# A change to a kernel

A Trainium2 kernel in Tile. Each change is traced through the code before it is run; then its result is given, and at the end why.

## The inputs

From the reference program:

~~~python
D_MODEL = 1024
BATCH = 1
SEQ = 1024
DEPTH = 1
DEC_BATCH = 1
DEC_SEQ = 32
PAST_LEN = 128
CHUNK = 64
SSM_WIDTH = 256
SSM_GROUP = 16
SSM_GROUPS = SSM_WIDTH // SSM_GROUP
SSM_STATE = 64
SGU_WIDTH = 256
SGU_CHUNK = 128
SGU_GROUPS = 4
SGU_GROUP_DIM = SGU_WIDTH // SGU_GROUPS
SB_HEADS = 8
SB_HEAD_DIM = 64
SB_WIDTH = SB_HEADS * SB_HEAD_DIM
SB_BLOCK = 128
N_BRANCH = 3
FFN_HIDDEN = ((8 * D_MODEL + 3 * 256 - 1) // (3 * 256)) * 256
IN_WIDTH = SSM_WIDTH + 2 * SGU_WIDTH + 3 * SB_WIDTH + N_BRANCH * D_MODEL
IN_SPLITS = (SSM_WIDTH,
             SSM_WIDTH + SGU_WIDTH,
             SSM_WIDTH + 2 * SGU_WIDTH,
             SSM_WIDTH + 2 * SGU_WIDTH + SB_WIDTH,
             SSM_WIDTH + 2 * SGU_WIDTH + 2 * SB_WIDTH,
             SSM_WIDTH + 2 * SGU_WIDTH + 3 * SB_WIDTH)
EPS = 1e-6
kernel_name = "hybrid_stream_s5_gmlp_stickbreak_step"
~~~

The reference program's inputs, by name, type and shape:

~~~text
x_prompt: float32 [1, 1024, 1024]
x_sample: float32 [1, 32, 1024]
state_ssm_re: float32 [1, 1, 16, 64]
state_ssm_im: float32 [1, 1, 16, 64]
cache_sb_k: float32 [1, 1, 8, 128, 64]
cache_sb_v: float32 [1, 1, 8, 128, 64]
norm_mix: float32 [1, 1024]
w_in: float32 [1, 1024, 5376]
ssm_a_re: float32 [1, 16, 64]
ssm_a_im: float32 [1, 16, 64]
ssm_b_re: float32 [1, 16, 64, 16]
ssm_b_im: float32 [1, 16, 64, 16]
ssm_c_re: float32 [1, 16, 16, 64]
ssm_c_im: float32 [1, 16, 16, 64]
ssm_d: float32 [1, 256]
ssm_log_dt: float32 [1, 16]
ssm_w_glu: float32 [1, 256, 512]
sgu_norm: float32 [1, 256]
sgu_w: float32 [1, 4, 128, 128]
sgu_b: float32 [1, 4, 128]
w_branch_a: float32 [1, 256, 1024]
w_branch_b: float32 [1, 256, 1024]
w_branch_c: float32 [1, 512, 1024]
w_out: float32 [1, 1024, 1024]
norm_ffn: float32 [1, 1024]
w_gate_up: float32 [1, 1024, 5632]
w_down: float32 [1, 2816, 1024]
norm_final: float32 [1024]
~~~

## The kernel

This version passes the check below. Parts that the changes do not touch are left out, as marked.

~~~python
import math
from contextlib import ExitStack
import concourse.bass as bass
import concourse.tile as tile
from concourse import mybir
from concourse._compat import with_exitstack
from concourse.masks import make_identity
F32 = mybir.dt.float32
F32R = mybir.dt.float32r
BF16 = mybir.dt.bfloat16
I32 = mybir.dt.int32
AF = mybir.ActivationFunctionType
OP = mybir.AluOpType
TP, TS = 1024, 32
T = TP + TS
DM = 1024
KT = DM // 128
NA = 512
NB = T - NA
HALF = (NA, NB)
CHUNKS = ((0, 0, 512, 0), (1, 0, 272, 512), (1, 272, 272, 784))
BLOCKS = tuple((128 * b, 128, b // 4, 128 * (b % 4)) for b in range(8)) + ((1024, 32, 1, 512),)
NH = 8
FF = 2816
EPS = 1e-6
NP = 134
PI2 = 2.0 * math.pi
def dram_bcast(ap, n, off=0):
    return bass.AP(tensor=ap.tensor, offset=ap.offset + off, ap=[[0, 128], [1, n]])
def cmul(eng, t1, t2, dr, di, ar, ai, br, bi):
    eng.tensor_mul(t1, ar, br)
    eng.tensor_mul(t2, ai, bi)
    eng.tensor_sub(dr, t1, t2)
    eng.tensor_mul(t1, ar, bi)
    eng.tensor_mul(t2, ai, br)
    eng.tensor_add(di, t1, t2)
@with_exitstack
def trunk_kernel(ctx: ExitStack, tc: tile.TileContext,
# ... lines 39 to 45 left out
    v, g, s, pe, sp = nc.vector, nc.gpsimd, nc.scalar, nc.tensor, nc.sync
    PSUM, DRAM = bass.MemoryType.PSUM, bass.MemoryType.DRAM
    def pool(name, bufs=1, space=None):
        if space is DRAM:
            return tc.tile_pool(name=name, bufs=bufs, space=space)
        if space is not None:
            return tc.tile_pool(name=name, bufs=bufs, space=space, reuse_waits="tile")
        return tc.tile_pool(name=name, bufs=bufs, reuse_waits="tile")
    consts = ctx.enter_context(pool("consts"))
    dram = ctx.enter_context(pool("dram", 1, DRAM))
    ring = ctx.enter_context(pool("ring", 4))
    hx = ctx.enter_context(pool("hx", 4))
    xp, xs = x_prompt[0], x_sample[0]
    win = w_in[0].rearrange("(k p) c -> p k c", p=128)
    def x_rows(b):
        return xp[128 * b:128 * b + 128] if b < 8 else xs
    q_d = [dram.tile([2, 2, 64, T], F32, name=f"q_d{i}") for i in range(4)]
    k_d = [dram.tile([2, 2, 64, T], F32, name=f"k_d{i}") for i in range(4)]
    v_d = [dram.tile([TP, 256], F32, name=f"v_d{i}") for i in range(4)]
    vs_d = dram.tile([32, 512], F32, name="vs_d")
    us_d = dram.tile([256, 8, NP], F32, name="us_d")
    ys_d = dram.tile([256, 8, NP], F32, name="ys_d")
    AHEAD = (7, 0)
    LATER, SOONER = 4000, 1000
    sig_d = [[[dram.tile([128, HALF[h]], F32, name=f"sig_d{h}_{m}_{br}") for br in range(3)] for m in range(AHEAD[h])]
             for h in range(2)]
    y_d = [[dram.tile([2, 128, HALF[h]], F32, name=f"y_d{k}_{h}") for h in range(2)] for k in range(8)]
    ident = consts.tile([128, 128], F32, name="ident")
    make_identity(nc, ident)
    identb = consts.tile([128, 128], BF16, name="identb")
    v.tensor_copy(identb, ident)
    maskb = consts.tile([128, 128], BF16, name="maskb")
    v.memset(maskb, 0.0)
    g.affine_select(maskb, maskb, pattern=[[-1, 128]], base=0, channel_multiplier=1,
                    compare_op=OP.is_gt, fill=-1e30)
    def split_weights(src, hi=None, lo=None):
        wh = hi if hi is not None else ring.tile([128, 1024], F32R, name="wh")
        wl = lo if lo is not None else ring.tile([128, 1024], F32R, name="wl")
        raw = ring.tile([128, 1024], F32, name="raw", bufs=2)
        o = 0
        for a in src if isinstance(src, list) else [src]:
            if len(a.shape) == 3:
                n = a.shape[1] * a.shape[2]
                sp.dma_start(raw[:, o:o + n].rearrange("p (a b) -> p a b", b=a.shape[2]), a)
                o += n
            else:
                sp.dma_start(raw, a)
        s.activation(wh, raw, AF.Copy)
        g.tensor_sub(wl, raw, wh.bitcast(F32))
        return wh, wl
    def fm_unit(src, c0):
        return [a.rearrange("p (k c) -> p k c", c=128) for a in split_weights(src[:, :, c0:c0 + 128])]
    def tm_units(src, c0):
        us = [split_weights(src[:, 4 * i:4 * i + 4, c0:c0 + 256]) for i in range(2)]
        return [[a.rearrange("p (k c) -> p k c", c=256) for a in u] for u in us]
    def tm_sample(ps, xt2, us):
        for k in range(KT):
            for e in range(2):
                pe.matmul(ps, xt2[:, k, :], us[k // 4][e][:, k % 4], start=(k == 0 and e == 0), stop=(k == KT - 1 and e == 1))
    def add_pair(dst, ps, tmp):
        s.activation(tmp, ps[32:64], AF.Copy)
        v.tensor_add(dst, ps[0:32], tmp)
    def tm_dense(ps, xt, off, rows, us):
        for k in range(KT):
            mm3(ps, xt[0][:, k, off:off + rows], xt[1][:, k, off:off + rows],
                us[k // 4][0][:, k % 4], us[k // 4][1][:, k % 4], k == 0, k == KT - 1)
    def mm3(ps, ah, al, bh, bl, start, stop):
        pe.matmul(ps, ah, bh, start=start, stop=False)
        pe.matmul(ps, ah, bl, start=False, stop=False)
        pe.matmul(ps, al, bh, start=False, stop=stop)
    def fm_dense(ps, unit, xt, o, n, k0=0, nk=KT):
        for k in range(nk):
            mm3(ps, unit[0][:, k0 + k], unit[1][:, k0 + k], xt[0][:, k0 + k, o:o + n], xt[1][:, k0 + k, o:o + n],
                k == 0, k == nk - 1)
    def fm_steps(ps, unit, xt, o, n):
        for k in range(KT):
            mm3(ps, unit[0][:, k], unit[1][:, k], xt[0][:, k, o:o + n], xt[1][:, k, o:o + n], k == 0, k == KT - 1)
            yield 3 * n / 2400.0
    def rstd_of(wk, ss, rows, more=EPS):
        m = wk.tile([128, 4], F32, name="rs_m", bufs=2)
# ... lines 126 to 136 left out
    def rms_rstd(wk, src, rows):
        ss = wk.tile([128, 1], F32, name="rs_ss", bufs=2)
        junk = wk.tile([128, 1024], F32, name="junk", bufs=1)
        s.activation(junk[0:rows], src, AF.Square, scale=1.0 / 32, accum_out=ss[0:rows])
        return rstd_of(wk, ss[0:rows], rows)
    def norm_T(wk, psp, tag, src, dst, gb, rows, hl, off, pair=None):
        r = rms_rstd(wk, src, rows)
        v.scalar_tensor_tensor(dst, src, r, gb[0:rows], op0=OP.mult, op1=OP.mult)
        for q in range(2):
            pt = psp.tile([128, 512], F32, name="ptn", tag=tag, bufs=2)
            for e in range(4):
                k = 4 * q + e
                pe.transpose(pt[:, 128 * e:128 * e + rows], dst[:, 128 * k:128 * k + 128], ident[0:rows, 0:rows])
            pv = pt.rearrange("p (a b) -> p a b", b=128)[:, :, 0:rows]
            hi = hl[0][:, 4 * q:4 * q + 4, off:off + rows]
            s.activation(hi, pv, AF.Copy)
            lo = hl[1][:, 4 * q:4 * q + 4, off:off + rows]
            v.tensor_sub(lo, pv, hi.bitcast(F32))
            if pair is not None:
                g.tensor_copy(pair[:, 4 * q:4 * q + 4, 0:32], hi.bitcast(F32))
                g.tensor_copy(pair[:, 4 * q:4 * q + 4, 32:64], lo.bitcast(F32))
    def half_tile(p, name, tag, dt=F32R):
        return p.tile([128, 8, NB], dt, name=name, tag=tag)
    xn = [(half_tile(hx, f"xnh{h}", "hx"), half_tile(hx, f"xnl{h}", "hx")) for h in range(2)]
    with ExitStack() as ph1:
        ps1 = ph1.enter_context(pool("ps1", 2, PSUM))
        qk = ph1.enter_context(pool("qk", 1))
        kk = ph1.enter_context(pool("kk", 1))
        sam = ph1.enter_context(pool("sam", 1))
        def ps_tile(tag):
            return ps1.tile([128, 512], F32, name="p_" + tag, tag=tag)
        QS = sam.tile([128, 4, 128], F32, name="QS")
        KS = sam.tile([128, 4, 160], F32, name="KS")
        xn2 = sam.tile([128, 8, 64], F32R, name="xn2")
        g.memset(QS, 0.0)
        v_units = []
        with pool("p0", 1) as p0:
            gmix = p0.tile([128, 1024], F32, name="gmix")
            for b in (0, 1, 2, 3, 4, 5, 8, 6, 7):
                t0, rows, h, off = BLOCKS[b]
                xt = p0.tile([128, 1024], F32, name="xt", bufs=3)
                sp.dma_start(xt[0:rows], x_rows(b))
                if b == 0:
                    sp.dma_start(gmix, dram_bcast(norm_mix, 1024))
                if b < 2:
                    v_units.append(tm_units(win, 1792 + 256 * b))
                xg = p0.tile([128, 1024], F32, name="xg", bufs=2)
                norm_T(p0, ps1, "t", xt[0:rows], xg[0:rows], gmix, rows, xn[h], off, xn2 if b == 8 else None)
        def v_dense(wk):
            us = v_units
            for b, hc in [(b, hc) for b in range(6) for hc in range(2)] + [(b, hc) for hc in range(2) for b in (8, 6, 7)]:
                t0, rows, h, off = BLOCKS[b]
                if b == 8:
                    ps = ps_tile("d")[0:64, 0:256]
                    tm_sample(ps, xn2, us[hc])
                    vs = wk.tile([32, 256], F32, name="v32", bufs=2)
                    add_pair(vs, ps, vs)
                    sp.dma_start(sb_v_s[0, 0, 4 * hc:4 * hc + 4].rearrange("h t d -> t h d"),
                                 vs.rearrange("t (h d) -> t h d", d=64))
                    sp.dma_start(vs_d[:, 256 * hc:256 * hc + 256], vs)
                    continue
                ps = ps_tile("d")[0:rows, 0:256]
                tm_dense(ps, xn[h], off, rows, us[hc])
                tc.cur_priority -= SOONER
                v32 = wk.tile([128, 256], F32, name="v32", bufs=2)
                s.activation(v32, ps, AF.Copy)
                sp.dma_start(sb_v_p[0, 0, 4 * hc:4 * hc + 4, t0:t0 + 128].rearrange("h t d -> t h d"),
                             v32.rearrange("t (h d) -> t h d", d=64))
                vc = wk.tile([128, 4, 128], F32R, name="vc", bufs=2)
                v4 = v32.rearrange("p (h d) -> p h d", d=64)
                for e in range(2):
                    o = 64 * e
                    hi = vc[:, e::2, o:o + 64]
                    s.activation(hi, v4[:, e::2, :], AF.Copy)
                    v.tensor_sub(vc[:, e::2, 64 - o:128 - o], v4[:, e::2, :], hi.bitcast(F32))
                for i in range(2):
                    sp.dma_start(v_d[2 * hc + i][t0:t0 + 128, :],
                                 vc[:, 2 * i:2 * i + 2].rearrange("p a b -> p (a b)").bitcast(F32))
                tc.cur_priority += SOONER
        def qk_dense(wk, hp):
            k32 = kk.tile([128, T], F32, name="k32", bufs=1)
            def k_out(q):
                pt = ps_tile("av")
                if q == 4:
                    pe.transpose(pt[0:32, 0:128], k32[:, TP:T], ident)
                    kts = kk.tile([32, 128], F32, name="kts", tag="kt", bufs=3)
                    s.activation(kts, pt[0:32, 0:128], AF.Copy)
                    sp.dma_start(sb_k_s[0, 0, 2 * hp:2 * hp + 2].rearrange("h t d -> t h d"),
                                 kts.rearrange("t (h d) -> t h d", d=64))
                    return
                for e in range(2):
                    b = 2 * q + e
                    pe.transpose(pt[:, 128 * e:128 * e + 128], k32[:, 128 * b:128 * b + 128], ident)
                kt = kk.tile([128, 2, 128], F32, name="kt", bufs=3)
                s.activation(kt, pt[:, 0:256].rearrange("p (a b) -> p a b", b=128), AF.Copy)
                for h2 in range(2):
                    sp.dma_start(sb_k_p[0, 0, 2 * hp + h2, 256 * q:256 * q + 256].rearrange("(b t) d -> t b d", t=128),
                                 kt[:, :, 64 * h2:64 * h2 + 64])
            rest = []
            for which in (1, 0):
                unit = fm_unit(win, 768 + 512 * which + 128 * hp)
                dst = (q_d, k_d)[which][hp]
                for h, o, n, t0 in CHUNKS:
                    ps = ps_tile("d")[:, 0:n]
                    for i, c in enumerate(fm_steps(ps, unit, xn[h], o, n)):
                        yield c
                        if i in (3, 7) and rest and not which:
                            k_out(rest.pop(0))
                            yield 0.22
                    tc.cur_priority -= SOONER
                    qe = wk.tile([128, 2, 512], F32R, name="qe", bufs=2)
                    s.activation(qe[:, 0, 0:n], ps, AF.Copy)
                    full = k32[:, t0:t0 + n] if which else ps
                    if which:
                        s.activation(full, ps, AF.Copy)
                    v.tensor_sub(qe[:, 1, 0:n], full, qe[:, 0, 0:n].bitcast(F32))
                    for h2 in range(2):
                        sp.dma_start(dst[h2].rearrange("l d t -> d l t")[:, :, t0:t0 + n],
                                     qe[64 * h2:64 * h2 + 64, :, 0:n].bitcast(F32))
                    tc.cur_priority += SOONER
                    if not which and t0 + n == T:
                        for h2 in range(2):
                            r = slice(64 * h2, 64 * h2 + 64)
                            c = 32 * hp
                            v.tensor_copy(QS[r, hp, c:c + 32], full[r, n - 32:n])
                if which:
                    v.tensor_copy(KS[:, hp, 128:160], k32[:, TP:T])
                    rest = list(range(5))
        def sgu_consts(wk):
            WT = wk.tile([128, 4, 128], F32, name="WT")
            BB = wk.tile([128, 2, 128], F32, name="BB")
            gs = wk.tile([128, 256], F32, name="gs")
            sp.dma_start(gs, dram_bcast(sgu_norm, 256))
            sp.dma_start(WT, sgu_w[0].rearrange("g t s -> t g s"))
            for h2 in range(2):
                sp.dma_start(BB[64 * h2:64 * h2 + 64],
                             bass.AP(tensor=sgu_b.tensor, offset=sgu_b.offset + 128 * h2, ap=[[0, 64], [256, 2], [1, 128]]))
            return WT, BB, gs
        def sgu(wk, WT, BB, gs):
# ... lines 276 to 281 left out
            VN = wk.tile([128, 9, 256], F32, name="VN")
            us = tm_units(win, 512)
            for b, (t0, rows, h, off) in enumerate(BLOCKS):
                st = wk.tile([128, 2], F32, name="st", bufs=2)
                sm, ss = st[0:rows, 0:1], st[0:rows, 1:2]
                vb = wk.tile([128, 256], F32, name="vb", bufs=2)
                if b == 8:
                    ps = ps_tile("d")[0:64, 0:256]
                    tm_sample(ps, xn2, us)
                    add_pair(vb[0:32], ps, wk.tile([32, 256], F32, name="jk", bufs=1))
# ... lines 292 to 298 left out
                jk = wk.tile([128, 256], F32, name="jk", bufs=1)
# ... lines 300 to 304 left out
            for ft in range(2):
                UB = wk.tile([128, T], F32, name="UB", bufs=1)
# ... lines 307 to 311 left out
                for q in range(3):
# ... lines 313 to 323 left out
                    yt = wk.tile([128, 512], F32, name="yt", bufs=2)
# ... lines 325 to 330 left out
                    yo = wk.tile([128, 2, 512], F32R, name="yo", bufs=2)
# ... lines 332 to 336 left out
        def s5_setup(pl, keep):
            rows = pl.tile([128, 128], F32, name="rows")
# ... lines 339 to 341 left out
            lt = pl.tile([40, 2], F32, name="lt")
# ... lines 343 to 346 left out
            sm = pl.tile([128, 46, 8], F32, name="sm")
            s0 = keep.tile([128, 2, 8], F32, name="s0")
# ... lines 349 to 352 left out
            def new():
                cnt[0] += 1
                return sm[:, cnt[0] - 1, :]
            dt, t, mag, ang, k, r, x2, sn, cs = [new() for _ in range(9)]
            ex = [new() for _ in range(3)]
            def exp(dst, src):
                kf, rr, ki = ex
                v.tensor_scalar(rr, src, 88.0, -87.0, op0=OP.min, op1=OP.max)
# ... lines 361 to 402 left out
            def renorm(xr, xi):
                v.tensor_mul(t1, xr, xr)
                v.tensor_mul(t2, xi, xi)
                v.tensor_add(t1, t1, t2)
                v.tensor_scalar(t1, t1, -0.5, 1.5, op0=OP.mult, op1=OP.add)
                v.tensor_mul(xr, xr, t1)
                v.tensor_mul(xi, xi, t1)
            renorm(cs, sn)
            Pr = pl.tile([128, 8, 9], F32, name="Pr")
            Pi = pl.tile([128, 8, 9], F32, name="Pi")
# ... lines 413 to 416 left out
            te = pl.tile([128, 2, 8, 64], F32, name="te")
            def double(xr, xi, w):
                br, bi = [a[:, :, w:w + 1].to_broadcast([128, 8, w]) for a in (xr, xi)]
                cmul(v, te[:, 0, :, 0:w], te[:, 1, :, 0:w], xr[:, :, w + 1:2 * w + 1], xi[:, :, w + 1:2 * w + 1],
                     xr[:, :, 1:w + 1], xi[:, :, 1:w + 1], br, bi)
# ... lines 422 to 427 left out
            R8 = keep.tile([128, 8, NP], F32, name="R8")
# ... lines 429 to 431 left out
            Er = keep.tile([128, 8, NP], F32, name="Er")
            Ei = keep.tile([128, 8, NP], F32, name="Ei")
# ... lines 434 to 465 left out
            braw = pl.tile([128, 2, 8, 16], F32, name="braw")
            for n, b in enumerate((ssm_b_re, ssm_b_im)):
                sp.dma_start(braw[:, n], bass.AP(tensor=b.tensor, offset=b.offset, ap=[[16, 128], [2048, 8], [1, 16]]))
            Br = pl.tile([128, 8, 16], F32, name="Br")
            Bi = pl.tile([128, 8, 16], F32, name="Bi")
            tb = pl.tile([128, 2, 8, 16], F32, name="tb")
            fb = [a[:, :, None].to_broadcast([128, 8, 16]) for a in (fr, fi)]
            cmul(v, tb[:, 0], tb[:, 1], Br, Bi, braw[:, 0], braw[:, 1], fb[0], fb[1])
            big = pl.tile([128, 2, 8, 8, 16], F32, name="big")
            tg = pl.tile([128, 2, 4, 9, 16], F32, name="tg")
# ... lines 476 to 480 left out
            BT = keep.tile([128, 2, 8, 128], F32, name="BT")
# ... lines 482 to 487 left out
            craw = pl.tile([128, 2, 128], F32, name="craw")
# ... lines 489 to 495 left out
            CT = pl.tile([128, 2, 8, 16], F32, name="CT")
            v.tensor_copy(CT, pt[:, 0:256].rearrange("p (n a b) -> p n a b", n=2, b=16))
            CAr = keep.tile([128, 8, 9, 16], F32, name="CAr")
            CAi = keep.tile([128, 8, 9, 16], F32, name="CAi")
# ... lines 500 to 504 left out
            Bd = pl.tile([128, 2, 8, 32], F32, name="Bd", tag="te")
# ... lines 506 to 510 left out
            KK = pl.tile([32, 8, 128], F32, name="KK", tag="big")
# ... lines 512 to 520 left out
            dc = pl.tile([32, 8], F32, name="dc")
            dr = pl.tile([8, 32], F32, name="dr")
# ... lines 523 to 526 left out
            eye = pl.tile([32, 16], F32, name="eye")
            v.tensor_add(eye, ident[0:32, 0:16], ident[0:32, 16:32])
            td = pl.tile([32, 8, 16], F32, name="td")
            v.tensor_mul(td, eye[:, None, :].to_broadcast([32, 8, 16]), dc[:, :, None].to_broadcast([32, 8, 16]))
            v.tensor_add(KK[:, :, 0:16], KK[:, :, 0:16], td)
            D = keep.tile([128, 16, 128], F32, name="D")
# ... lines 533 to 537 left out
        def ua_dense(wk):
            for ft in range(2):
                unit = fm_unit(win, 128 * ft)
                ua = wk.tile([128, 8, NP], F32, name="ua", tag="s5b", bufs=4)
# ... lines 542 to 552 left out
        def s5_main(pl, S):
            U = pl.tile([128, 16, NP], F32, name="U", tag="s5b", bufs=4)
# ... lines 555 to 557 left out
            V = pl.tile([128, 2, 8, NP], F32, name="V", tag="s5b", bufs=4)
# ... lines 559 to 565 left out
            W = pl.tile([128, 2, 8, NP], F32, name="W", tag="s5b", bufs=4)
            X = V
            Q = pl.tile([128, 2, 8, NP], F32, name="Q", tag="s5b", bufs=4)
# ... lines 569 to 584 left out
            Z = W
            cmul(v, Q[:, 0], Q[:, 1], Z[:, 0], Z[:, 1], Er, Ei, X[:, 0], X[:, 1])
            fin = pl.tile([128, 4, 8], F32, name="fin")
# ... lines 588 to 592 left out
            fo = pl.tile([32, 128], F32, name="fo", tag="sgl", bufs=1)
# ... lines 594 to 597 left out
            Y = Q.rearrange("p a b n -> p (a b) n")
            G = X.rearrange("p a b n -> p (a b) n")
# ... lines 600 to 613 left out
            gw = pl.tile([128, 2, 1024], F32R, name="gw", tag="s5b", bufs=4)
# ... lines 615 to 625 left out
            yh = pl.tile([128, 2, 8 * NP], F32R, name="yh", tag="s5b", bufs=4)
            yl = pl.tile([128, 2, 8 * NP], F32R, name="yl", tag="s5b", bufs=4)
# ... lines 628 to 631 left out
            za = pl.tile([128, 2, T], F32, name="za", tag="s5b", bufs=4)
            for c in range(4):
                for m in range(2):
                    pz = []
                    for e in range(2):
                        ps = ps_tile("av")[:, 0:n]
                        mt = 128 * (m + 2 * e)
                        fill(1.3)
                        for k in range(2):
                            mm3(ps, wh[:, k, mt:mt + 128], wl[:, k, mt:mt + 128],
                                yh[:, k, n * c:n * c + n], yl[:, k, n * c:n * c + n], k == 0, k == 1)
                        pz.append(ps)
                    sg = pl.tile([128, 2 * NP], F32, name="sgl", bufs=1)
                    s.activation(sg, pz[1], AF.Sigmoid)
                    p3 = pz[0].rearrange("p (j n) -> p j n", n=NP)
                    s3 = sg.rearrange("p (j n) -> p j n", n=NP)
                    for lo, cnt, base in ((0, 128, 0), (129, 4, TP)):
                        dst = za[:, m, base:base + 8 * cnt].rearrange("p (n j) -> p j n", j=8)[:, 2 * c:2 * c + 2, :]
                        v.tensor_mul(dst, p3[:, :, lo:lo + cnt], s3[:, :, lo:lo + cnt])
            for m in range(2):
                yo = pl.tile([128, 2, T], F32R, name="yoa", tag="s5b", bufs=4)
                s.activation(yo[:, 0], za[:, m], AF.Copy)
                v.tensor_sub(yo[:, 1], za[:, m], yo[:, 0].bitcast(F32))
                for h in range(2):
                    sp.dma_start(y_d[m][h].rearrange("l p t -> p l t"), yo[:, :, NA * h:NA * h + HALF[h]].bitcast(F32))
        def attention(at, qk_tasks):
            cnt = [0]
            def load_head(hp, h2):
                kt = at.tile([128, TP], F32R, name="kst", bufs=2)
                sp.dma_start(kt.bitcast(F32), k_d[hp][h2].rearrange("l d t -> (l d) t")[:, 0:TP])
                vt = at.tile([128, 8, 128], F32R, name="vt", bufs=2)
                sp.dma_start(vt.bitcast(F32), v_d[hp].rearrange("(sb s) c -> s sb c", s=128)[:, :, 128 * h2:128 * h2 + 128])
                return kt, vt
            heads = {}
            ck = sample_past(at)
            diags = [[at.tile([128, 512], F32R, name=f"wd{i}{e}") for e in range(2)] for i in range(2)]
            for d in diags:
                for a in d:
                    g.tensor_scalar(a[:, 0:128], ident, 0.0, None, op0=OP.mult)
            def stage_a(hp, tp, h2):
                if (hp, h2) not in heads:
                    heads[hp, h2] = load_head(hp, h2)
                kst = heads[hp, h2][0]
                q2 = at.tile([128, 2, 256], F32R, name="q2", bufs=3)
                for e in range(2):
                    sp.dma_start(q2[64 * e:64 * e + 64].bitcast(F32),
                                 q_d[hp][h2].rearrange("l d t -> d l t")[:, :, 256 * tp:256 * tp + 256])
                ws = []
                for tt in range(2):
                    i = 2 * tp + tt
                    n = 128 * (i + 1)
                    cs = ((0, max(n, 256)),) if n <= 512 else (((0, 384), (384, 256)) if n == 640 else
                                                             ((0, 384), (384, 384)) if n == 768 else
                                                             ((0, 512), (512, n - 512)))
                    sg = at.tile([128, 1024], F32, name="sg", bufs=4)
                    om = at.tile([128, 1025], F32, name="om", bufs=3)
                    g.memset(om[:, n:n + 1], 1.0)
                    for c0, w in cs:
                        z = ps_tile("z")
                        last = c0 + w >= n
                        pe.matmul(z[:, 0:w], q2[:, 0, 128 * tt:128 * tt + 128], kst[:, c0:c0 + w], start=True, stop=False)
                        pe.matmul(z[:, 0:w], q2[:, 1, 128 * tt:128 * tt + 128], kst[:, c0:c0 + w], start=False, stop=not last)
                        if last:
                            d0 = n - 128 - c0
                            pe.matmul(z[:, d0:d0 + 128], identb, maskb, start=False, stop=True)
                        e = min(w, n - c0)
                        s.activation(om[:, c0:c0 + e], z[:, 0:e], AF.Sigmoid, scale=-0.125)
                        s.activation(sg[:, c0:c0 + e], z[:, 0:e], AF.Sigmoid, scale=0.125)
                    rev = om[:, 0:n][:, ::-1]
                    v.tensor_tensor_scan(rev, rev, rev, 1.0, op0=OP.mult, op1=OP.bypass)
                    v.tensor_mul(sg[:, 0:n], sg[:, 0:n], om[:, 1:n + 1])
                    ws.append(sg)
                    yield ws, 2 * n / 2400.0 + 0.06
            def stage_b(hp, tp, h2, ws):
                vt = heads[hp, h2][1]
                av = ps_tile("av")[:, 0:256]
                hl = {}
                def turn(p):
                    pt = ps_tile("t")
                    diag = p == tp
                    for e in range(4):
                        if diag and e == 0:
                            continue
                        sb, tt = 2 * p + 1 - e // 2, e % 2
                        pe.transpose(pt[:, 128 * e:128 * e + 128], ws[tt][:, 128 * sb:128 * sb + 128], ident)
                    lo = 128 if diag else 0
                    if diag:
                        wh, wl = diags[cnt[0] % 2]
                        cnt[0] += 1
                    else:
                        wh = at.tile([128, 512], F32R, name="wth", bufs=2)
                        wl = at.tile([128, 512], F32R, name="wtl", bufs=2)
                    s.activation(wh[:, lo:512], pt[:, lo:512], AF.Copy)
                    v.tensor_sub(wl[:, lo:512], pt[:, lo:512], wh[:, lo:512].bitcast(F32))
                    hl[p] = wh, wl
                def apply(p):
                    wh, wl = hl.pop(p)
                    for i in range(2):
                        lhs = vt[:, 2 * p + 1 - i, :]
                        pe.matmul(av, lhs, wh[:, 256 * i:256 * i + 256], start=(p == 0 and i == 0), stop=False)
                        pe.matmul(av, lhs, wl[:, 256 * i:256 * i + 256], start=False, stop=(p == tp and i == 1))
                for p in range(tp + 1):
                    turn(p)
                    yield 0.44
                    if p:
                        apply(p - 1)
                        yield 0.44
                apply(tp)
                a, b = slice(64 * h2, 64 * h2 + 64), slice(64 - 64 * h2, 128 - 64 * h2)
                yo = at.tile([128, 2, 256], F32R, name="yo", bufs=1)
                ty = yo[:, 1].bitcast(F32)
                s.activation(ty[a], av[b], AF.Copy)
                v.tensor_add(ty[a], av[a], ty[a])
                s.activation(yo[a, 0], ty[a], AF.Copy)
                v.tensor_sub(yo[a, 1], ty[a], yo[a, 0].bitcast(F32))
                o = 256 * (tp % 2)
                sp.dma_start(y_d[4 + hp][tp // 2].rearrange("l p t -> p l t")[a, :, o:o + 256], yo[a].bitcast(F32))
                yield 0.44
            units = [(hp, 3 - tp if 2 * hp + h2 == 7 else tp, h2) for hp in range(4) for h2 in range(2) for tp in range(4)]
            ratio = 0.7
            def run_a(u):
                for ws, c in stage_a(*u):
                    fill(ratio * c)
                return ws
            ws = run_a(units[0])
            for i, u in enumerate(units):
                nxt, done = None, True
                if i + 1 < len(units):
                    if (units[i + 1][0], 0) not in heads:
                        finish(qk_tasks[units[i + 1][0]])
                    nxt = stage_a(*units[i + 1])
                    done = False
                for c in stage_b(*u, ws):
                    fill(ratio * c)
                    if not done:
                        try:
                            wn, c = next(nxt)
                            fill(ratio * c)
                        except StopIteration:
                            done = True
                if not done:
                    for wn, c in nxt:
                        fill(ratio * c)
                if nxt is not None:
                    ws = wn
                if i == 30:
                    sample_attention(at, ck)
        def sample_past(wk):
            ck = wk.tile([128, 8, 64], F32, name="ck")
            sp.dma_start(ck, cache_sb_k[0, 0].rearrange("h s d -> s h d"))
            return ck
        def sample_attention(wk, ck):
            pt = ps_tile("t")
            for hp in range(4):
                pe.transpose(pt[:, 128 * hp:128 * hp + 128], ck[:, 2 * hp:2 * hp + 2].rearrange("p a b -> p (a b)"), ident)
            s.activation(KS[:, :, 0:128], pt.rearrange("p (a b) -> p a b", b=128), AF.Copy)
            cv = wk.tile([128, 1024], F32, name="cv", tag="kst", bufs=2)
            CV = cv[:, 0:512].rearrange("p (h d) -> p h d", d=64)
            VS = cv[0:32, 512:1024]
            sp.dma_start(CV, cache_sb_v[0, 0].rearrange("h s d -> s h d"))
            sp.dma_start(VS, vs_d)
            po = ps_tile("av")
            for gr in range(2):
                z = ps_tile("z")
                for e in range(4):
                    hp, r = e, slice(64 * gr, 64 * gr + 64)
                    pe.matmul(z[:, 0:160], QS[r, hp, :], KS[r, hp, :], start=(e == 0), stop=(e == 3))
                sg = wk.tile([128, 1024], F32, name="sgs", tag="sg", bufs=4)[:, 0:160]
                om = wk.tile([128, 1025], F32, name="oms", tag="om", bufs=3)[:, 0:161]
                s.activation(sg, z[:, 0:160], AF.Sigmoid, scale=0.125)
                s.activation(om[:, 0:160], z[:, 0:160], AF.Sigmoid, scale=-0.125)
                v.memset(om[:, 160:161], 1.0)
                for e in range(4):
                    for a, fill in ((sg, 0.0), (om, 1.0)):
                        d = a[32 * e:32 * e + 32, 128:160]
                        g.affine_select(d, d, pattern=[[-1, 32]], base=0, channel_multiplier=1,
                                        compare_op=OP.is_gt, fill=fill)
                rev = om[:, 0:160][:, ::-1]
                v.tensor_tensor_scan(rev, rev, rev, 1.0, op0=OP.mult, op1=OP.bypass)
                v.tensor_mul(sg, sg, om[:, 1:161])
                pt = ps_tile("t")
                pe.transpose(pt[:, 0:128], sg[:, 0:128], ident)
                pe.transpose(pt[0:32, 128:256], sg[:, 128:160], ident)
                wt = wk.tile([128, 512], F32, name="wts", tag="wtl", bufs=2)
                v.tensor_copy(wt[:, 0:128], pt[:, 0:128])
                v.tensor_copy(wt[0:32, 128:256], pt[0:32, 128:256])
                for e in range(4):
                    h = 2 * e + gr
                    o = po[64 * gr:64 * gr + 64, 32 * e:32 * e + 32]
                    pe.matmul(o, CV[:, h, :], wt[:, 32 * e:32 * e + 32], start=True, stop=False)
                    pe.matmul(o, VS[:, 64 * h:64 * h + 64], wt[0:32, 128 + 32 * e:160 + 32 * e], start=False, stop=True)
            yo = wk.tile([128, 2, 256], F32R, name="yos", tag="yo", bufs=1)[:, :, 0:128]
            v.tensor_copy(yo[:, 0], po[:, 0:128])
            v.tensor_sub(yo[:, 1], po[:, 0:128], yo[:, 0].bitcast(F32))
            for hp in range(4):
                sp.dma_start(y_d[4 + hp][1].rearrange("l p t -> p l t")[:, :, 512:544],
                             yo[:, :, 32 * hp:32 * hp + 32].bitcast(F32))
        def gate_ahead(wk, half, m):
            for br in range(3):
                unit = fm_unit(win, 2304 + 1024 * br + 128 * m)
                for h, o, n, t0 in CHUNKS:
                    if h != half:
                        continue
                    ps = ps_tile("d")[:, 0:n]
                    yield from fm_steps(ps, unit, xn[h], o, n)
                    sg = wk.tile([128, 512], F32, name="sga", tag="qe", bufs=2)[:, 0:n]
                    s.activation(sg, ps, AF.Sigmoid)
                    sp.dma_start(sig_d[half][m][br][:, o:o + n], sg)
        tasks = []
        credit = [0.0]
        low = [0]
        def fill(us):
            credit[0] += us
            tc.cur_priority += low[0]
            fill_(us)
            tc.cur_priority -= low[0]
        def fill_(us):
            while tasks and credit[0] > 0:
                try:
                    credit[0] -= next(tasks[0])
                except StopIteration:
                    tasks.pop(0)
        def finish(task):
            while task in tasks:
                fill(1.0)
# ... lines 857 to 859 left out
        with pool("s5k", 1) as s5k:
            sgc = sgu_consts(s5k)
            with pool("s5t", 1) as s5t, pool("pv", 1) as pv:
                S = s5_setup(s5t, s5k)
# ... lines 864 to 866 left out
            low[0] = LATER
            with pool("sgu", 1) as sg:
                sgu(sg, *sgc)
            with pool("s5m", 1) as s5m:
                ua_dense(s5m)
                s5_main(s5m, S)
        with pool("at", 1) as at:
            attention(at, qk_tasks)
        while tasks:
            fill(1.0)
    late = ctx.enter_context(pool("late", 1))
    hy = ctx.enter_context(pool("hy", 4))
    ps2 = ctx.enter_context(pool("ps2", 6, PSUM))
    hS = late.tile([32, 1024], F32, name="hS")
    mt2 = late.tile([128, 8, 64], F32R, name="mt2")
    gb = late.tile([128, 1024], F32, name="gb", tag="g", bufs=1)
    def ps_any():
        return ps2.tile([128, 512], F32, name="p2", tag="p2")
    H = [None, None]
    def h_rows(b):
        return H[b // 4][:, b % 4, :] if b < 8 else hS
    def load_h(half, after):
        H[half] = hx.tile([128, 4, 1024], F32, name=f"h{half}", tag="hx")
        v.tensor_copy(H[half][:, 0, 0:1], after[:, 0:1])
        sp.dma_start(H[half], xp[NA * half:NA * half + NA].rearrange("(b t) c -> t b c", t=128))
        if half:
            sp.dma_start(hS, xs)
    def gates(half, wk):
# ... lines 895 to 902 left out
        def gate(m):
            sig = []
            for br in range(3):
                sg = wk.tile([128, NB], F32, name="sgg", bufs=6)
# ... lines 907 to 919 left out
        for i, m in enumerate(order):
# ... lines 921 to 923 left out
            acc = wk.tile([128, NB], F32, name="acc", bufs=2)
# ... lines 925 to 943 left out
    def out_proj(half, mt):
        wo = w_out[0].rearrange("(k p) c -> p k c", p=128)
        for q in range(4):
            us = tm_units(wo, 256 * q)
            for b, (t0, rows, h, off) in enumerate(BLOCKS):
# ... lines 949 to 951 left out
                if b == 8:
                    ps = ps_any()[0:64, 0:256]
                    tm_sample(ps, mt2, us)
                    tmp = late.tile([32, 512], F32, name="htmp")[:, 0:256]
# ... lines 956 to 961 left out
    def norm2(half, wk, xt):
        for b, (t0, rows, h, off) in enumerate(BLOCKS):
            if h != half:
                continue
            xb = wk.tile([128, 1024], F32, name="xb")
            norm_T(wk, ps2, "t2", h_rows(b), xb[0:rows], gb, rows, xt, off)
# ... lines 968 to 972 left out
    with pool("wf", 2) as wk:
# ... lines 974 to 978 left out
        gfin = late.tile([128, 1024], F32, name="gfin", tag="g", bufs=1)
        sp.dma_start(gfin, bass.AP(tensor=norm_final.tensor, offset=norm_final.offset, ap=[[0, 128], [1, 1024]]))
        x2 = (xA, xB)
        wgu = w_gate_up[0].rearrange("(k p) c -> p k c", p=128)
        NG = FF // 256
        def up_group(gr):
            act = hy.tile([128, 2, 2 * T], F32R, name="act", tag="hy")
# ... lines 986 to 990 left out
            for e, (h, o, n, t0) in order:
# ... lines 992 to 994 left out
                sl = wk.tile([128, 512], F32, name="sl", bufs=2)
# ... lines 996 to 1005 left out
        def final_norm(b, ss):
# ... lines 1007 to 1009 left out
            yo = wk.tile([128, 1024], F32, name="xb")
# ... lines 1011 to 1021 left out
        def down_groups(parts, last):
# ... lines 1023 to 1029 left out
            for b in (0, 1, 2, 8, 3, 4, 5, 6, 7) if last else (8, 0, 1, 2, 3, 4, 5, 6, 7):
                t0, rows, h, off = BLOCKS[b]
                hr = h_rows(b)
                if last:
                    ss = wk.tile([128, 2], F32, name="ss2")
                for n in range(2):
                    cs = slice(512 * n, 512 * n + 512)
                    if b == 8:
# ... lines 1038 to 1042 left out
                        tmp = late.tile([32, 512], F32, name="htmp")
# ... lines 1044 to 1051 left out
                    if last:
                        junk = wk.tile([128, 1024], F32, name="junk", bufs=1)
# ... lines 1054 to 1068 left out
_INS = ["x_prompt", "x_sample", "state_ssm_re", "state_ssm_im", "cache_sb_k", "cache_sb_v",
# ... lines 1070 to 1072 left out
_OUTS = [(1, 1024, 1024), (1, 32, 1024), (1, 1, 16, 64), (1, 1, 16, 64), (1, 1, 8, 1024, 64), (1, 1, 8, 1024, 64),
         (1, 1, 16, 64), (1, 1, 16, 64), (1, 1, 8, 32, 64), (1, 1, 8, 32, 64), (1, 1, 32, 256)]
def kernel(**inputs):
# ... lines 1076 to 1081 left out
    for name in _INS:
        a = _np.ascontiguousarray(inputs[name])
        arrays[f"in_{name}_dram"] = a
        args.append(nc.dram_tensor(f"in_{name}_dram", a.shape, mybir.dt.from_np(a.dtype), kind="ExternalInput").ap())
    for i, shape in enumerate(_OUTS):
        args.append(nc.dram_tensor(f"out_{i}_dram", shape, F32, kind="ExternalOutput").ap())
# ... lines 1088 to 1092 left out
~~~

## The check

Each version is built for the chip and then run in the instruction-level simulator with its race detector on. The run must end, and the outputs must be finite and agree with the reference within bounds. A version can fail by a data race, a semaphore race, a deadlock, NaN or inf, wrong values, a read of memory that it has not written, or a refusal by the build. The simulator fills memory that was never written with NaN and refuses most reads of bytes that still belong to an earlier tile. Tile gives a tile its slot at its first write; tiles of one tag take their slots in the order in which the code first writes them, while other ready work may be reordered; a deadlock over slots is found when the kernel is built.

## Change 1, to the kernel above

~~~diff
--- before.py
+++ after.py
@@ -53,7 +53,7 @@
         return tc.tile_pool(name=name, bufs=bufs, reuse_waits="tile")
     consts = ctx.enter_context(pool("consts"))
     dram = ctx.enter_context(pool("dram", 1, DRAM))
-    ring = ctx.enter_context(pool("ring", 4))
+    rings = []
     hx = ctx.enter_context(pool("hx", 4))
     xp, xs = x_prompt[0], x_sample[0]
     win = w_in[0].rearrange("(k p) c -> p k c", p=128)
@@ -61,11 +61,11 @@
         return xp[128 * b:128 * b + 128] if b < 8 else xs
     q_d = [dram.tile([2, 2, 64, T], F32, name=f"q_d{i}") for i in range(4)]
     k_d = [dram.tile([2, 2, 64, T], F32, name=f"k_d{i}") for i in range(4)]
-    v_d = [dram.tile([TP, 256], F32, name=f"v_d{i}") for i in range(4)]
+    v_d = [dram.tile([TP + 1, 128], F32, name=f"v_d{i}") for i in range(4)]
     vs_d = dram.tile([32, 512], F32, name="vs_d")
     us_d = dram.tile([256, 8, NP], F32, name="us_d")
     ys_d = dram.tile([256, 8, NP], F32, name="ys_d")
-    AHEAD = (7, 0)
+    AHEAD = (7, 4)
     LATER, SOONER = 4000, 1000
     sig_d = [[[dram.tile([128, HALF[h]], F32, name=f"sig_d{h}_{m}_{br}") for br in range(3)] for m in range(AHEAD[h])]
              for h in range(2)]
@@ -79,9 +79,9 @@
     g.affine_select(maskb, maskb, pattern=[[-1, 128]], base=0, channel_multiplier=1,
                     compare_op=OP.is_gt, fill=-1e30)
     def split_weights(src, hi=None, lo=None):
-        wh = hi if hi is not None else ring.tile([128, 1024], F32R, name="wh")
-        wl = lo if lo is not None else ring.tile([128, 1024], F32R, name="wl")
-        raw = ring.tile([128, 1024], F32, name="raw", bufs=2)
+        wh = hi if hi is not None else rings[-1].tile([128, 1024], F32R, name="wh")
+        wl = lo if lo is not None else rings[-1].tile([128, 1024], F32R, name="wl")
+        raw = rings[-1].tile([128, 1024], F32, name="raw", bufs=2)
         o = 0
         for a in src if isinstance(src, list) else [src]:
             if len(a.shape) == 3:
@@ -160,6 +160,7 @@
     xn = [(half_tile(hx, f"xnh{h}", "hx"), half_tile(hx, f"xnl{h}", "hx")) for h in range(2)]
     with ExitStack() as ph1:
         ps1 = ph1.enter_context(pool("ps1", 2, PSUM))
+        rings.append(ph1.enter_context(pool("ring1", 4)))
         qk = ph1.enter_context(pool("qk", 1))
         kk = ph1.enter_context(pool("kk", 1))
         sam = ph1.enter_context(pool("sam", 1))
@@ -184,6 +185,10 @@
                 norm_T(p0, ps1, "t", xt[0:rows], xg[0:rows], gmix, rows, xn[h], off, xn2 if b == 8 else None)
         def v_dense(wk):
             us = v_units
+            z = wk.tile([1, 128], F32, name="vz")
+            v.memset(z, 0.0)
+            for i in range(4):
+                sp.dma_start(v_d[i][0:1, :], z)
             for b, hc in [(b, hc) for b in range(6) for hc in range(2)] + [(b, hc) for hc in range(2) for b in (8, 6, 7)]:
                 t0, rows, h, off = BLOCKS[b]
                 if b == 8:
@@ -202,16 +207,8 @@
                 s.activation(v32, ps, AF.Copy)
                 sp.dma_start(sb_v_p[0, 0, 4 * hc:4 * hc + 4, t0:t0 + 128].rearrange("h t d -> t h d"),
                              v32.rearrange("t (h d) -> t h d", d=64))
-                vc = wk.tile([128, 4, 128], F32R, name="vc", bufs=2)
-                v4 = v32.rearrange("p (h d) -> p h d", d=64)
-                for e in range(2):
-                    o = 64 * e
-                    hi = vc[:, e::2, o:o + 64]
-                    s.activation(hi, v4[:, e::2, :], AF.Copy)
-                    v.tensor_sub(vc[:, e::2, 64 - o:128 - o], v4[:, e::2, :], hi.bitcast(F32))
                 for i in range(2):
-                    sp.dma_start(v_d[2 * hc + i][t0:t0 + 128, :],
-                                 vc[:, 2 * i:2 * i + 2].rearrange("p a b -> p (a b)").bitcast(F32))
+                    sp.dma_start(v_d[2 * hc + i][1 + t0:129 + t0, :], v32[:, 128 * i:128 * i + 128])
                 tc.cur_priority += SOONER
         def qk_dense(wk, hp):
             k32 = kk.tile([128, T], F32, name="k32", bufs=1)
@@ -657,22 +654,33 @@
         def attention(at, qk_tasks):
             cnt = [0]
             def load_head(hp, h2):
-                kt = at.tile([128, TP], F32R, name="kst", bufs=2)
+                kt = at.tile([128, TP], F32R, name="kst", bufs=3)
                 sp.dma_start(kt.bitcast(F32), k_d[hp][h2].rearrange("l d t -> (l d) t")[:, 0:TP])
-                vt = at.tile([128, 8, 128], F32R, name="vt", bufs=2)
-                sp.dma_start(vt.bitcast(F32), v_d[hp].rearrange("(sb s) c -> s sb c", s=128)[:, :, 128 * h2:128 * h2 + 128])
+                va = at.tile([128, 12, 64], F32, name="va", bufs=1)
+                vt = at.tile([128, 12, 2, 64], F32R, name="vt", bufs=3)
+                vb = vt[:, :, 1, :].bitcast(F32)
+                for tl, r0 in ((va, 0), (vb, 1)):
+                    src = v_d[hp][r0:r0 + TP, 64 * h2:64 * h2 + 64].rearrange("(b s) c -> s b c", s=128)
+                    sp.dma_start(tl[:, 0:8], src)
+                    if r0:
+                        sp.dma_start(tl[0:127, 8:12], src[0:127, 1::2])
+                        sp.dma_start(tl[127:128, 8:12], v_d[hp][0:1, None, 64 * h2:64 * h2 + 64].to_broadcast([1, 4, 64]))
+                    else:
+                        sp.dma_start(tl[:, 8:12], src[:, 1::2])
+                v.tensor_sub(va, va, vb)
+                s.activation(vt[:, :, 0, :], va, AF.Copy)
+                v.tensor_sub(vt[:, :, 1, :], va, vt[:, :, 0, :].bitcast(F32))
                 return kt, vt
             heads = {}
-            ck = sample_past(at)
             diags = [[at.tile([128, 512], F32R, name=f"wd{i}{e}") for e in range(2)] for i in range(2)]
             for d in diags:
-                for a in d:
-                    g.tensor_scalar(a[:, 0:128], ident, 0.0, None, op0=OP.mult)
+                for e, a in enumerate(d):
+                    g.tensor_scalar(a[:, 0:128], ident, 0.0, 1.0 - e, op0=OP.mult, op1=OP.add)
             def stage_a(hp, tp, h2):
                 if (hp, h2) not in heads:
                     heads[hp, h2] = load_head(hp, h2)
                 kst = heads[hp, h2][0]
-                q2 = at.tile([128, 2, 256], F32R, name="q2", bufs=3)
+                q2 = at.tile([128, 2, 256], F32R, name="q2", bufs=2)
                 for e in range(2):
                     sp.dma_start(q2[64 * e:64 * e + 64].bitcast(F32),
                                  q_d[hp][h2].rearrange("l d t -> d l t")[:, :, 256 * tp:256 * tp + 256])
@@ -683,9 +691,7 @@
                     cs = ((0, max(n, 256)),) if n <= 512 else (((0, 384), (384, 256)) if n == 640 else
                                                              ((0, 384), (384, 384)) if n == 768 else
                                                              ((0, 512), (512, n - 512)))
-                    sg = at.tile([128, 1024], F32, name="sg", bufs=4)
-                    om = at.tile([128, 1025], F32, name="om", bufs=3)
-                    g.memset(om[:, n:n + 1], 1.0)
+                    om = at.tile([128, 1024], F32, name="om", bufs=4)
                     for c0, w in cs:
                         z = ps_tile("z")
                         last = c0 + w >= n
@@ -696,15 +702,17 @@
                             pe.matmul(z[:, d0:d0 + 128], identb, maskb, start=False, stop=True)
                         e = min(w, n - c0)
                         s.activation(om[:, c0:c0 + e], z[:, 0:e], AF.Sigmoid, scale=-0.125)
-                        s.activation(sg[:, c0:c0 + e], z[:, 0:e], AF.Sigmoid, scale=0.125)
                     rev = om[:, 0:n][:, ::-1]
                     v.tensor_tensor_scan(rev, rev, rev, 1.0, op0=OP.mult, op1=OP.bypass)
-                    v.tensor_mul(sg[:, 0:n], sg[:, 0:n], om[:, 1:n + 1])
-                    ws.append(sg)
+                    ws.append(om)
                     yield ws, 2 * n / 2400.0 + 0.06
+            avs = {}
             def stage_b(hp, tp, h2, ws):
                 vt = heads[hp, h2][1]
-                av = ps_tile("av")[:, 0:256]
+                if h2 == 0:
+                    avs[hp, tp] = ps_tile("av")
+                av2 = avs[hp, tp]
+                av = av2[:, 256 * h2:256 * h2 + 256]
                 hl = {}
                 def turn(p):
                     pt = ps_tile("t")
@@ -727,7 +735,8 @@
                 def apply(p):
                     wh, wl = hl.pop(p)
                     for i in range(2):
-                        lhs = vt[:, 2 * p + 1 - i, :]
+                        b = 8 + p if p == tp and i == 0 else 2 * p + 1 - i
+                        lhs = vt[:, b].rearrange("p l d -> p (l d)")
                         pe.matmul(av, lhs, wh[:, 256 * i:256 * i + 256], start=(p == 0 and i == 0), stop=False)
                         pe.matmul(av, lhs, wl[:, 256 * i:256 * i + 256], start=False, stop=(p == tp and i == 1))
                 for p in range(tp + 1):
@@ -737,18 +746,20 @@
                         apply(p - 1)
                         yield 0.44
                 apply(tp)
-                a, b = slice(64 * h2, 64 * h2 + 64), slice(64 - 64 * h2, 128 - 64 * h2)
-                yo = at.tile([128, 2, 256], F32R, name="yo", bufs=1)
-                ty = yo[:, 1].bitcast(F32)
-                s.activation(ty[a], av[b], AF.Copy)
-                v.tensor_add(ty[a], av[a], ty[a])
-                s.activation(yo[a, 0], ty[a], AF.Copy)
-                v.tensor_sub(yo[a, 1], ty[a], yo[a, 0].bitcast(F32))
-                o = 256 * (tp % 2)
-                sp.dma_start(y_d[4 + hp][tp // 2].rearrange("l p t -> p l t")[a, :, o:o + 256], yo[a].bitcast(F32))
+                if h2:
+                    ty = at.tile([64, 512], F32, name="ty")
+                    yo = at.tile([64, 2, 512], F32R, name="yo")
+                    s.activation(ty, av2[64:128], AF.Copy)
+                    v.tensor_add(ty, av2[0:64], ty)
+                    s.activation(yo[:, 0], ty, AF.Copy)
+                    v.tensor_sub(yo[:, 1], ty, yo[:, 0].bitcast(F32))
+                    o = 256 * (tp % 2)
+                    for e in range(2):
+                        sp.dma_start(y_d[4 + hp][tp // 2].rearrange("l p t -> p l t")[64 * e:64 * e + 64, :, o:o + 256],
+                                     yo[:, :, 256 * e:256 * e + 256].bitcast(F32))
                 yield 0.44
-            units = [(hp, 3 - tp if 2 * hp + h2 == 7 else tp, h2) for hp in range(4) for h2 in range(2) for tp in range(4)]
-            ratio = 0.7
+            units = [(hp, 3 - tp if hp == 3 else tp, h2) for hp in range(4) for tp in range(4) for h2 in range(2)]
+            ratio = 1.0
             def run_a(u):
                 for ws, c in stage_a(*u):
                     fill(ratio * c)
@@ -775,17 +786,18 @@
                 if nxt is not None:
                     ws = wn
                 if i == 30:
-                    sample_attention(at, ck)
+                    sample_attention(at)
         def sample_past(wk):
-            ck = wk.tile([128, 8, 64], F32, name="ck")
+            ck = wk.tile([128, 8, 64], F32, name="ck", tag="va", bufs=1)
             sp.dma_start(ck, cache_sb_k[0, 0].rearrange("h s d -> s h d"))
             return ck
-        def sample_attention(wk, ck):
+        def sample_attention(wk):
+            ck = sample_past(wk)
             pt = ps_tile("t")
             for hp in range(4):
                 pe.transpose(pt[:, 128 * hp:128 * hp + 128], ck[:, 2 * hp:2 * hp + 2].rearrange("p a b -> p (a b)"), ident)
             s.activation(KS[:, :, 0:128], pt.rearrange("p (a b) -> p a b", b=128), AF.Copy)
-            cv = wk.tile([128, 1024], F32, name="cv", tag="kst", bufs=2)
+            cv = wk.tile([128, 1024], F32, name="cv", tag="kst", bufs=3)
             CV = cv[:, 0:512].rearrange("p (h d) -> p h d", d=64)
             VS = cv[0:32, 512:1024]
             sp.dma_start(CV, cache_sb_v[0, 0].rearrange("h s d -> s h d"))
@@ -796,8 +808,8 @@
                 for e in range(4):
                     hp, r = e, slice(64 * gr, 64 * gr + 64)
                     pe.matmul(z[:, 0:160], QS[r, hp, :], KS[r, hp, :], start=(e == 0), stop=(e == 3))
-                sg = wk.tile([128, 1024], F32, name="sgs", tag="sg", bufs=4)[:, 0:160]
-                om = wk.tile([128, 1025], F32, name="oms", tag="om", bufs=3)[:, 0:161]
+                sg = wk.tile([128, 160], F32, name="sgs", bufs=2)
+                om = wk.tile([128, 1024], F32, name="oms", tag="om", bufs=4)[:, 0:161]
                 s.activation(sg, z[:, 0:160], AF.Sigmoid, scale=0.125)
                 s.activation(om[:, 0:160], z[:, 0:160], AF.Sigmoid, scale=-0.125)
                 v.memset(om[:, 160:161], 1.0)
@@ -820,7 +832,7 @@
                     o = po[64 * gr:64 * gr + 64, 32 * e:32 * e + 32]
                     pe.matmul(o, CV[:, h, :], wt[:, 32 * e:32 * e + 32], start=True, stop=False)
                     pe.matmul(o, VS[:, 64 * h:64 * h + 64], wt[0:32, 128 + 32 * e:160 + 32 * e], start=False, stop=True)
-            yo = wk.tile([128, 2, 256], F32R, name="yos", tag="yo", bufs=1)[:, :, 0:128]
+            yo = wk.tile([128, 2, 512], F32R, name="yos", tag="yo")[:, :, 0:128]
             v.tensor_copy(yo[:, 0], po[:, 0:128])
             v.tensor_sub(yo[:, 1], po[:, 0:128], yo[:, 0].bitcast(F32))
             for hp in range(4):
@@ -874,6 +886,7 @@
             attention(at, qk_tasks)
         while tasks:
             fill(1.0)
+    rings.append(ctx.enter_context(pool("ring", 4)))
     late = ctx.enter_context(pool("late", 1))
     hy = ctx.enter_context(pool("hy", 4))
     ps2 = ctx.enter_context(pool("ps2", 6, PSUM))
~~~

### Trace

1. The hunks, in order.
 - `ring` pool becomes a list `rings`; `v_d` goes from `[TP, 256]` to `[TP + 1, 128]`; `AHEAD` becomes `(7, 4)`.
 - `split_weights` takes `rings[-1]`; `ring1` opens inside `ph1`, and `ring` reopens after it.
 - `v_dense` zeroes row 0 of each `v_d`, drops `vc`, and stores `v32` at rows `1 + t0`.
 - `load_head`: `kst` 3 slots, new `va` (1), `vt` `[128, 12, 2, 64]` (3), seven instructions more.
 - `ck` moves to tag `va`; `diags` receive 1 and 0; `q2` has 2 slots; `sg` is gone from `stage_a`; `om` is 1024 wide in 4 slots.
 - `stage_b`: one `av` bank for two heads, variant blocks 8 to 11, new `ty`/`yo`; `units` reordered; `ratio` 1.0.
 - `sample_attention`: tags `va`, `kst`, `sgs`, `om`, `yo`.

2. Is the new sum equal to the old one? Old weight: sig_s times the suffix product, that is P_{s+1} − P_s, with P_s the scanned `om`. Summed by parts: Σ P_s (v_{s−1} − v_s) + P_n v_{n−1}, with P_n = 1 and v_{−1} = 0. `va` loads rows `0:1024` of `v_d`, so row s is v_{s−1} (row 0 the zeros); `vb` loads rows `1:1025`, so row s is v_s. `v.tensor_sub(va, va, vb)` gives the difference. The end term needs v_s omitted at the last row: the DMA into `tl[127:128, 8:12]` reads the zero row 0, giving v_{s−1} − 0. `src[:, 1::2]` gives blocks 1, 3, 5, 7, and `8 + p` is block 2p+1. The identity holds.

3. What of the tile `tt = 0`, which ends at block 2tp? `turn` skips e = 0 on the diagonal, leaving columns 0:128 at the `diags` constant: `1.0 - e` gives 1 for `wh` and 0 for `wl`. With P = 1 over block 2tp+1 the variant block telescopes to v_{128(2tp+1)−1}, exactly the end term. At tp = 0: columns 0:128 of the average get block 1's telescoped v_127, plus block 0 with P. At tp = 3: p = 0..2 use blocks 2p+1 and 2p, while p = 3 uses index 11 and block 6. Masked positions have z = −1e30, so sigmoid(−0.125 z) is 1 and they telescope too; `is_gt` keeps s < t. The values agree.

4. Matmul shapes: `vt[:, b]` is `[128, 2, 64]`, flattened to 128 columns: high part in output partitions 0:64, low in 64:128. Both heads use that layout, head h2 in columns 256·h2. `ty` copies `av2[64:128]` and adds `av2[0:64]`; the add has one PSUM input. Head e goes to `y_d` rows `64 * e`, as before.

5. Does the second head's `start=True` hurt the first head's half of the bank? The Trainium skill's PSUM page says `first_mm` clears bits and not data over the bank. The (hp, tp, 0) group ends with `stop` before (hp, tp, 1) starts; MATMULs start and complete in program order, and both are in one bank of one tile. No later matmul accumulates onto columns 0:256. `ty` reads after both groups, by tile dependency.

6. Slots of `av` (2). The pair tile is held from unit h2 = 0 through h2 = 1. `k_out` takes its `av` slots before attention and returns them after its ScalarE copy; it depends on `k32`, `kt` and `ident`, none of which waits on attention. `units[30]` is (3, 0, 0), so `sample_attention` runs with avs[3, 0] held: `po` takes the other slot and its readers `yos` do not need unit 31's bank. No cycle is formed.

7. Slots of `kst` and `vt` (3). (0,0) and (0,1) are held; (1,0) is loaded beside stage_b of (0,3,1), third slot; (1,1) is loaded beside stage_b of (1,0,0), when (0,0)'s last reader, stage_b of (0,3,0), is already written. At i = 30 `cv` takes the third while heads 6 and 7 hold at most two. `om` (4): two for u, two for u+1; at i = 30 unit 30's two are finished, so both `oms` fit beside unit 31's. `q2` (2) is only used within stage_a. `va` (1): its readers are the subtraction, the copy and the second subtraction; `ck` follows head (3,1).

8. First reads. All twelve `va` and `vb` blocks are filled: 0:8 fully, 8:12 rows 0:127 plus row 127. Row 0 of `v_d` is written by the `z` DMA from a memset tile. The V rows are written before attention, since `pv` closes with `s5t`; the call itself is in left-out lines. `vt[:, :, 1, :]` is overwritten only after the first subtraction read it, same engine, tracked tile. `om[:, n]` is no longer read in stage_a; `sgs` and `oms[:, 160]` are written first. `pt[:, 0:128]` on the diagonal is still unread through `lo`.

9. New operands: GpSimd `tensor_scalar` writes SBUF only. DMA destinations at partition 127 are plain dim-0 slices; the step-0 dimension is on the source, which may repeat. The three SBUF-to-SBUF VectorE subtractions start at partition 0 in both inputs. The DMA through `.bitcast(F32)` is replaced by F32R writes of both halves of `vt` before the matmuls.

10. Space while `at` is open. `at`: kst 12288, va 3072, vt 18432, q2 4096, om 16384, sgs 1280, ty 2048, yo 4096, four `wd` 8192, wth and wtl 8192; total 78080. Outside it: ident, identb, maskb 1024; hx 4 × 17408 = 69632; ring1 40960; qk 8192; k32 4224 and kt 3072; QS 2048, KS 2560, xn2 2048; total 133760. Sum 211840. The SBUF page gives 224 − 16, about 208 KiB, so about 1,000 bytes remain on the printed tiles. Any unprinted constant above that would refuse it; none is shown. `pv` shrinks by 4096 and grows by 512 for `vz`.

11. `rings`: every ph1 task is drained by `while tasks` before `ph1` closes, so no ring1 tile is used after; later calls take the new pool. Its late footprint is unchanged. New pool over old memory: Tile orders the reuse.

12. `AHEAD[1] = 4`: `gate_ahead` for half 1 visits chunks (1,0,272) and (1,272,272), filling columns 0:544 of `sig_d[1][m][br]`. Which (half, m) tasks are queued, and how `gate` reads them, is in left-out lines; `sig_d` is built per half, which matches a general use. No verdict rests on it.

13. Weighing: no fault was followed to a failure. The remaining risks are the space margin of about 1,000 bytes and the unseen consumers of `AHEAD`. The riskiest new access is the pair bank `av2`, read over 512 columns after two groups; it is closed by the first group's `stop` preceding the second's `start=True`, which clears bits and not data. The forecast is that the version passes.

Verdict before the run: it passes the check (chance of passing: 79 in 100).

### Result

The version passed the check. It also gave the right result on a Trainium2 chip.

## Why change 1 passed

A near version deadlocked:

~~~text
DeadlockException: Deadlock detected!
Tile wh_218 (needed by I-222, InstActivation from kernel.py::93) is waiting for a slot of tag 'wh' (without tag= or offset=, a tile's tag is its name) of pool 'ring1' (bufs=3); all of that tag's slots are held by wh_169, wh_175, wh_212.
Tile p_d_955 (needed by I-956, InstMatmult from kernel.py::113) is waiting for a slot of tag 'd' of pool 'ps1' (bufs=2); all of that tag's slots are held by p_d_895, p_d_925.
Tile raw_1492 (needed by I-1493, InstDMACopy from kernel.py::89) is waiting for a slot of tag 'raw' (without tag= or offset=, a tile's tag is its name) of pool 'ring1' (bufs=2); all of that tag's slots are held by raw_1392, raw_220.
[cut]
~~~

From that version to this one (the hunks that bear on the fault; one other is left out):

~~~diff
--- before.py
+++ after.py
@@ -161,5 +161,5 @@
     with ExitStack() as ph1:
         ps1 = ph1.enter_context(pool("ps1", 2, PSUM))
-        rings.append(ph1.enter_context(pool("ring1", 3)))
+        rings.append(ph1.enter_context(pool("ring1", 4)))
         qk = ph1.enter_context(pool("qk", 1))
         kk = ph1.enter_context(pool("kk", 1))
@@ -654,11 +654,10 @@
         def attention(at, qk_tasks):
             cnt = [0]
-            zrow = at.tile([1, 4, 64], F32, name="zrow")
-            v.memset(zrow, 0.0)
             def load_head(hp, h2):
                 kt = at.tile([128, TP], F32R, name="kst", bufs=3)
                 sp.dma_start(kt.bitcast(F32), k_d[hp][h2].rearrange("l d t -> (l d) t")[:, 0:TP])
                 va = at.tile([128, 12, 64], F32, name="va", bufs=1)
-                vb = at.tile([128, 12, 64], F32, name="vb", bufs=1)
+                vt = at.tile([128, 12, 2, 64], F32R, name="vt", bufs=3)
+                vb = vt[:, :, 1, :].bitcast(F32)
                 for tl, r0 in ((va, 0), (vb, 1)):
                     src = v_d[hp][r0:r0 + TP, 64 * h2:64 * h2 + 64].rearrange("(b s) c -> s b c", s=128)
@@ -675,5 +673,4 @@
                 return kt, vt
             heads = {}
-            ck = sample_past(at)
             diags = [[at.tile([128, 512], F32R, name=f"wd{i}{e}") for e in range(2)] for i in range(2)]
             for d in diags:
@@ -684,5 +681,5 @@
                     heads[hp, h2] = load_head(hp, h2)
                 kst = heads[hp, h2][0]
-                q2 = at.tile([128, 2, 256], F32R, name="q2", bufs=3)
+                q2 = at.tile([128, 2, 256], F32R, name="q2", bufs=2)
                 for e in range(2):
                     sp.dma_start(q2[64 * e:64 * e + 64].bitcast(F32),
@@ -790,10 +787,11 @@
                     ws = wn
                 if i == 30:
-                    sample_attention(at, ck)
+                    sample_attention(at)
         def sample_past(wk):
-            ck = wk.tile([128, 8, 64], F32, name="ck")
+            ck = wk.tile([128, 8, 64], F32, name="ck", tag="va", bufs=1)
             sp.dma_start(ck, cache_sb_k[0, 0].rearrange("h s d -> s h d"))
             return ck
-        def sample_attention(wk, ck):
+        def sample_attention(wk):
+            ck = sample_past(wk)
             pt = ps_tile("t")
             for hp in range(4):
~~~

The easiest break is the slot count of the weight pool. Blocks 0 and 1 each run `v_units.append(tm_units(win, 1792 + 256 * b))`, and `tm_units` calls `split_weights` twice, so four `wh` and four `wl` tiles are live together. `v_dense` alternates `hc` 0 and 1 over blocks 0 to 5, then runs blocks 8, 6, 7 for `hc` 0, so both `hc` 0 units stay held until after the `hc` 1 groups that need the fourth tile. `pool("ring1", 4)` gives exactly four.

The near version had `pool("ring1", 3)`. Its message matches: `wh_218` waits for tag `wh`, with three held by `wh_169`, `wh_175`, `wh_212`, likely both `hc` 0 units and the first of `hc` 1. `raw_220` is held, likely as input to the copy into `wh_218`. The waits for `p_d_955` and `raw_1492` likely follow. The deciding rule is the code's lifetimes with the slot accounting in the message. The kernel before change 1 had `pool("ring", 4)`.

A fourth slot costs 8192 bytes per partition. Dropping `zrow` (1024), the separate `vb` (3072), the separate `ck` (2048) and one `q2` slot (2048) frees exactly that.

The trace in hindsight. No step decided on the slot that the near version lacked. Step 11 treated `rings` only for pool lifetime and footprint and never counted the four live `wh` tiles; step 10 counted `ring1` only as bytes. Steps 2 to 9 closed the algebra and the attention slots, and step 10's 211840 bytes recount correctly.

Step 9 is false in "The DMA through `.bitcast(F32)` is replaced": `vb = vt[:, :, 1, :].bitcast(F32)` still receives three DMAs per head.

Step 8's order of `v_dense` and step 12's use of `AHEAD` rested on left-out lines. The pass settles the space margin and both of these doubts for the check, and the right result settles them for the chip.

To carry over. When a weight ring's pool is moved or resized, count the tiles of each tag that stay live across interleaved consumers, here two `tm_units` calls of two `split_weights` each, and compare that with `bufs`.
